# A change to a kernel

A Trainium2 kernel in Tile. Each change is traced through the code before it is run; then its result is given, and at the end why.

## The inputs

From the reference program:

~~~python
D_MODEL = 1024
BATCH = 1
SEQ = 256
DEPTH = 1
CHUNK = 64
Q_BLOCK = 128
TOKEN_BLOCK = 128
EPS = 1e-6
SB_HEADS = 8
SB_HEAD_DIM = 64
SB_WIDTH = SB_HEADS * SB_HEAD_DIM
MLA_HEADS = 8
MLA_NOPE_DIM = 64
MLA_ROPE_DIM = 32
MLA_QK_DIM = MLA_NOPE_DIM + MLA_ROPE_DIM
MLA_V_DIM = 64
MLA_Q_RANK = 384
MLA_KV_RANK = 256
MLA_WIDTH = MLA_HEADS * MLA_V_DIM
ROPE_THETA = 10000.0
MIX_WIDTH = SB_WIDTH + MLA_WIDTH
IN_SPLITS = (SB_WIDTH, 2 * SB_WIDTH, 3 * SB_WIDTH,
             3 * SB_WIDTH + MLA_Q_RANK,
             3 * SB_WIDTH + MLA_Q_RANK + MLA_KV_RANK)
IN_PROJ_WIDTH = 3 * SB_WIDTH + MLA_Q_RANK + MLA_KV_RANK + MLA_ROPE_DIM
PEER_HEADS = 8
PEER_N_KEYS = 128
PEER_N_EXPERTS = PEER_N_KEYS * PEER_N_KEYS
PEER_KEY_DIM = 256
PEER_HALF_DIM = PEER_KEY_DIM // 2
PEER_TOPK = 16
DEPTH_2 = 2
GRID_W = 64
CTX_LEN = 256
FOURIER_WIDTH = D_MODEL // 4
FOURIER_GROUPS = 4
FOURIER_GROUP_DIM = FOURIER_WIDTH // FOURIER_GROUPS
DIFF_WIDTH = D_MODEL - FOURIER_WIDTH
def setup_inputs(seed=0):
    out = dict(first_inputs(seed))
    for name, value in second_inputs(seed + 1).items():
        if name != "x":
            out[name + "_2"] = value
    return out
def setup_inputs(seed=0):
    import zlib
    import numpy as np
    out = dict(_drawn_inputs(seed))
    spreads = {}
    factors = {'cq_norm': 5.559,
     'ckv_norm': 3.715,
     'q_norm': 4.879,
     'k_norm': 4.94,
     'sb_out_norm': 4.996,
     'mla_out_norm': 5.003,
     'ffn_norm': 8.0,
     'peer_w_q': 4.932,
     'peer_sub_keys': 4.917,
     'peer_u': 5.431,
     'peer_v': 4.919,
     'mix_norm_g_2': 2.792,
     'ev_lambda_q2_2': 8.0,
     'ev_lambda_k2_2': 8.0,
     'ev_subln_g_2': 25.98,
     'od_pw1_b_2': 43.292,
     'od_dw_b_2': 34.499,
     'od_ln_g_2': 91.336,
     'od_ln_b_2': 200.0,
     'od_pw2_b_2': 156.907,
     'ada_b_2': 3.474,
     'ffn_norm_g_2': 8.0,
     'ev_lambda_q1_2': 6.025,
     'ev_lambda_k1_2': 3.77}
    for name, (base, spread) in spreads.items():
        noise = np.random.default_rng([zlib.crc32(name.encode()), seed]).standard_normal(out[name].shape)
        drawn = base * np.exp(spread * noise) if base else spread * noise
        out[name] = __import__('jax').numpy.asarray(drawn.astype(out[name].dtype))
    for name, factor in factors.items():
        out[name] = (out[name] * factor).astype(out[name].dtype)
    return out
~~~

## The kernel

This version passes the check below. Parts that the changes do not touch are left out, as marked.

~~~python
import math
from contextlib import ExitStack
import numpy as np
import concourse.bass as bass
import concourse.tile as tile
from concourse import mybir
F32 = mybir.dt.float32
F32R = mybir.dt.float32r
BF16 = mybir.dt.bfloat16
F16 = mybir.dt.float16
I32 = mybir.dt.int32
U32 = mybir.dt.uint32
# ... lines 13 to 17 left out
D = 1024
T = 256
KD = D // P
# ... lines 21 to 26 left out
NKEYS = 128
# ... lines 28 to 31 left out
TAPS = 31
U = KD * T
PE_TAPS = (7, 7, 7, 7, 7, 8, 12, 14)
DIAG = [sum(PE_TAPS[:j]) for j in range(KD)]
POOL_TAPS = (11, 11, 11, 11, 11, 10, 6, 5)
EARLY = 40
# ... lines 38 to 70 left out
def _vec_layout():
    at = 0
    for name, n in (
# ... lines 74 to 77 left out
        ("dw_b", 8), ("ln_g", 8), ("ln_b", 8), ("pw2_b", 8), ("final_g", 8), ("dw_w", 8 * TAPS),
# ... lines 79 to 85 left out
GROUP_STARTS = ("ident", "nones", "ct")
def _constants():
# ... lines 88 to 101 left out
    put("ident", np.eye(P))
# ... lines 103 to 137 left out
SETS = {
    AF.Silu: "silu_and_others", AF.Sin: "silu_and_others", AF.Exp: "natural_log_exp_and_others",
    AF.Ln: "natural_log_exp_and_others", AF.Gelu: "gelu_and_others", AF.Sigmoid: "sigmoid_and_others",
# ... lines 141 to 144 left out
class Tensor:
# ... lines 146 to 152 left out
    def transpose(self, out, x, ident):
        self.us += (P + 5) / 2400 * 2
        self.wait()
        return self.engine.transpose(out, x, ident)
# ... lines 157 to 186 left out
    def add(self, name):
        self[name] = max(self.pe.us, self.pe.last) + HOP
# ... lines 189 to 220 left out
class Norm:
# ... lines 222 to 236 left out
    def mm(self, part=None):
        own = max(1, self.own)
        groups = [[0, min(2, self.kc)]] + [[self.at(j), self.pairs[j][1] - self.pairs[j][0]] for j in range(own, len(self.pairs))]
        for i, (at, n) in enumerate(groups):
# ... lines 241 to 244 left out
            for k in range(n):
                self.net.pe.matmul(self.ps, self.net.con("ones"), self.s[:, at, k], start=(i == 0 and k == 0), stop=(i == len(groups) - 1 and k == n - 1))
    def rstd(self):
        net = self.net
        net.act(self.r, self.ps, AF.Ln, scale=1.0 / (self.kc * P), bias=net.eps)
        net.act(self.r, self.r, AF.Exp, scale=-0.5)
# ... lines 251 to 275 left out
class Pre:
    def __init__(self, net, x, gain, shift, raw, s, r, h, func=AF.Exp, raws=RAW, own=3):
# ... lines 278 to 280 left out
        self.rhi = net.arena(raw, KD, self.W, dt=F32R)
        self.rlo = net.arena(raw + n, KD, self.W, dt=F32R)
# ... lines 283 to 290 left out
    def pair(self, j, eng=None, sq=True):
        nc = self.net.nc
        for k in (2 * j, 2 * j + 1):
            nc.scalar.activation(self.rhi[:, k, :T], self.x[:, k], AF.Copy, scale=self.gain(k))
# ... lines 295 to 299 left out
    def tile(self, hi=None, lo=None):
        net = self.net
        if self.i == 0:
# ... lines 303 to 308 left out
            self.gen = self.norm.write(self.gain, hi or net.hh, lo or net.hl, self.h, self.shift)
        self.i += 1
        if self.i <= self.raws:
            return self.ahead.pop(0) if self.ahead else net.tile_t(self.rhi, self.rlo, n=self.W), True
        for _ in self.gen:
            pass
        return net.tile_t(hi or net.hh, lo or net.hl), False
# ... lines 316 to 345 left out
    def into(self, out, ps, raw, scale=None):
        nc = self.net.nc
        if raw:
            nc.vector.tensor_tensor(out, ps[:, :T], self.r, op=ALU.mult)
            if scale is not None:
                nc.vector.tensor_scalar(out, out, scale, None, op0=ALU.mult)
            for _ in range(self.rate[min(self.i, len(self.rate)) - 1]):
                self.write()
        else:
            self.net.copy(out, ps, **({} if scale is None else {"scale": scale}))
# ... lines 356 to 364 left out
class Net:
# ... lines 366 to 388 left out
    def arena(self, at, *dims, dt=F32):
        return self.place(at, *dims, dt=dt)
# ... lines 391 to 400 left out
            t = [self.at_free[len(self.at_free) - 4 + i] for i in range(n)]
            d = 0.2 if None in t else max(t) - self.pe.us
            if d <= 0:
                return
            yield d
    def table(self, func):
        group = SETS[func]
        if group != self.act_set:
            self.nc.scalar.preload_act_table_set(group)
            self.act_set = group
    def act(self, out, in_, func, **kw):
        self.table(func)
        return self.nc.scalar.activation(out, in_, func, **kw)
    def copy(self, out, in_, **kw):
        self.nc.scalar.activation(out, in_, AF.Copy, **kw)
    def bc(self, ap, n):
        return ap.unsqueeze(1).to_broadcast([ap.shape[0], n, ap.shape[1]])
    def vec(self, name, k=0, n=1, rows=P):
        at = VEC[name][0] + k
        return self.vecs[:rows, at:at + n]
    def con(self, name, rows=P, cols=None):
        at, n = CON[name]
        g = max(i for i in range(3) if GROUPS[i] <= at)
        at -= GROUPS[g]
        return self.cons[g][:rows, at:at + (cols or n)]
    def load_consts(self, g, t):
        lo, hi = GROUPS[g], GROUPS[g + 1]
        self.nc.sync.dma_start(t[:, :hi - lo], self.a["consts"][:, lo:hi])
        self.cons[g] = t
    def plan(self):
        a, w = self.a, []
        add = lambda name, cut, *idx: w.append((a[name][idx] if idx else a[name], cut))
        for i in range(6):
            add("w_in", 512, i)
        for i in range(4):
            add("w_sbv", 512, i)
        for kind, i in MAINS:
            if kind == "k":
                add("w_ukn", 512)
            elif kind == "v":
                add("w_ukv_v", 512)
            elif kind == "m":
                add("w_uq", 512, i)
            else:
                add("w_in", 512, 6 + i)
                add("w_in", 512, 10 + i)
        for name in ("w_om", "w_os"):
            for i in range(4):
                add(name, 512, i)
        for i in range(16):
            add("w_pq", 512 if i < 6 else 0, i)
# ... lines 452 to 458 stand in the diff
            add("ev_v", 512, 0, i)
        for i in range(DHEADS):
            add("ev_qkf", 512, DHEADS + i)
        for i in range(4):
            add("ev_v", 512, 1, i)
        for i in range(2):
            add("ev_qkf", 512, 2 * DHEADS + i)
        for i in range(KD):
            add("ev_out", 512, (i + 6) % KD)
# ... lines 468 to 477 stand in the diff
                    add("pw1", PWCUT, KD + j)
                for i in range(KD):
                    add("pw2", 512, i)
        self.w = w
        self.los = 1
        self.w_used = self.w_lo = self.w_hi = self.w_load = self.w_done = 0
        self.raw, self.highs, self.lows = {}, {}, {}
    def halves(self, i, n):
        return (slice(0, n // 2), slice(n // 2, n)) if i == 0 else (slice(0, n),)
    def _load(self):
        i = self.w_load
        if i < len(self.w):
            assert i < self.w_done + RING
            ap = self.w[i][0]
            self.raw[i] = self.place(18 * U + i % RING * D, ap.shape[1])
            for s in self.halves(i, ap.shape[1]):
                self.nc.sync.dma_start(self.raw[i][:, s], ap[:, s])
            self.w_load += 1
    def _hi(self):
        i = self.w_hi
        if i < len(self.w):
            while self.w_load <= i:
                self._load()
            src = self.raw[i]
            hi = self.t(self.wpool, [P, D], F32R, tag="wh", bufs=WHS)[:, :src.shape[1]]
            for s in self.halves(i, src.shape[1]):
                self.copy(hi[:, s], src[:, s])
            self.highs[i] = hi
            self.w_hi += 1
    def _lo(self):
        i = self.w_lo
        if i < len(self.w):
            while self.w_hi <= i:
                self._hi()
            src, hi = self.raw.pop(i), self.highs[i]
            n = src.shape[1]
            lo = self.place(18 * U + i % RING * D, n, dt=F32R)
            self.lo(lo, src, hi, n * self.w[i][1] // D // 32 * 32)
            self.lows[i] = lo
            self.w_lo += 1
    def next_w(self, ahead=True, open=0):
        i = self.w_used
        self.w_used += 1
        self.w_done = i - open
        while self.w_load < min(len(self.w), self.w_done + RING):
            self._load()
        while self.w_lo <= i:
            self._lo()
        if ahead:
            while self.w_hi < min(len(self.w), i + WHS - 1):
                self._hi()
# ... lines 529 to 539 left out
    def split(self, hi, lo, src, cut=None, hi_dve=False):
        if hi_dve:
            self.nc.vector.tensor_copy(hi, src)
        else:
            self.copy(hi, src)
        self.lo(lo, src, hi, cut)
# ... lines 546 to 561 left out
    def tile_t(self, xhi, xlo, ks=tuple(range(KD)), n=T, m=P, tag="mm"):
        w = self.next_w()
        ps = self.bank(tag)
        self.gemm_t(ps[:m, :n], w, 0, m, P, ks, xhi, xlo)
        return ps[:m, :n]
# ... lines 567 to 571 left out
    def acc_part(self, acc, w, ch, cl, k, low, start, stop):
# ... lines 573 to 576 left out
        if low:
            self.pe.matmul(o, vl[:, s], ch, start=False, stop=stop and k % 2 == 1)
        else:
            self.pe.matmul(o, vh[:, s], ch, start=start and k % 2 == 0, stop=False)
            self.pe.matmul(o, vh[:, s], cl, start=False, stop=False)
    def acc_steps(self, acc, w, ch, cl, first=False):
        for k in range(KD):
            self.acc_part(acc, w, ch, cl, k, False, first, False)
            if k == 5:
                yield
        for k in range(KD):
            self.acc_part(acc, w, ch, cl, k, True, False, False)
# ... lines 589 to 602 left out
    def run(self, upto=99):
        nc, ctx, a = self.nc, self.ctx, self.a
        self.placed, self.base = {}, -(-nc._sbuf_addr_for_side("left") // 32) * 32
        nc.alloc_sbuf_tensor("slab", [P, 18 * U + RING * D], F32)
# ... lines 607 to 612 left out
        self.hh = self.place(16 * U, KD, T, dt=F32R)
        self.hl = self.place(17 * U, KD, T, dt=F32R)
# ... lines 615 to 640 left out
    def rope_tables(self):
        nc = self.nc
        W = T // 4
        x, q = (self.arena(11 * U + i * 5 * W, 5, W) for i in range(2))
        ang, x1, tm, acc, pos = (self.arena(11 * U + (10 + i) * W, W) for i in range(5))
        pos = pos.bitcast(I32)
        hp = self.arena(11 * U + 15 * W, 1)
        nc.sync.dma_start(pos, self.a["positions"])
        yield
        rc = self.con("rope")
        magic = 12582912.0
        two_pi = 2.0 * math.pi
        def rnd(dst, src, scale):
            nc.vector.tensor_scalar(dst, src, scale, magic, op0=ALU.mult, op1=ALU.add)
# ... lines 655 to 674 left out
        for i, c in enumerate(pieces(m, 8, 4)):
# ... lines 676 to 688 left out
        for g in range(4):
            r, ts = slice(32 * g, 32 * g + 32), slice(g * W, (g + 1) * W)
            self.act(self.sinE[64:96, ts], acc[r], AF.Sin)
            self.act(self.cosE[64:96, ts], tm[r], AF.Sin, scale=-1.0, bias=hp[r])
# ... lines 693 to 698 left out
    def first_mixer(self, ctx):
        nc, a, ar = self.nc, self.a, self.arena
        sp = self.pool("As", 1, ctx=ctx)
        hh, hl = self.hh, self.hl
# ... lines 703 to 716 left out
        pre = Pre(self, self.xT, lambda k: self.vec("attn_norm", k), None, 0, ar(13 * U, 3, 2, T), r, scratch, raws=5)
# ... lines 718 to 741 left out
        for i, x in enumerate((qe, ke)):
            at = CON["mask"][0] + i * T
            nc.sync.dma_start(x[QR:], self.bc(a["consts"][QR:, at:at + T], HEADS))
        pk = self.tile_t(hh, hl, m=QR)
        self.copy(kpe[64:QR], pk[64:QR])
        nc.sync.dma_start(km[64:QR], self.bc(kpe[64:QR], HEADS))
        wq = nq.write(lambda k: self.vec("cq_norm", k), cqh, cql, scratch)
        wk = nk.write(lambda k: self.vec("ckv_norm", k), ckvh, ckvl, scratch[:, 4:])
# ... lines 750 to 752 left out
        pv = [self.bank("at") for _ in range(2)]
        for i in range(4):
            wh, wl = self.next_w()
            for kk in range(2):
                k = 2 * i + kk
                ws = slice(kk * 512, (kk + 1) * 512)
                for g in range(2):
                    ts = slice(g * P, (g + 1) * P)
                    self.mm3_n(pv[g], hh[:, k, ts], hl[:, k, ts], wh[:, ws], wl[:, ws], k == 0, k == KD - 1)
# ... lines 762 to 769 left out
        def qk(i):
            for x, scale in ((q2, 0.125), (k2, None)):
                ps = self.bank()
                w = self.next_w()
                for n, _ in enumerate(self.steps_t(ps[:, :T], w, 0, P, P, range(KD), hh, hl)):
                    if n == 11:
                        yield
                self.copy(x[:, i], ps[:, :T], **({} if scale is None else {"scale": scale}))
# ... lines 778 to 780 left out
        def main():
            for g in range(2):
                self.copy(v2[:, g], pv[g])
            self.freed(2, 3)
            for kind, p in MAINS:
# ... lines 786 to 797 left out
                elif kind == "v":
                    for g in range(2):
                        ps = self.bank()
                        ts = slice(g * P, (g + 1) * P)
                        for k in range(2):
                            ws = slice(k * 512, (k + 1) * 512)
                            self.mm3_n(ps, ckvh[:, k, ts], ckvl[:, k, ts], w[0][:, ws], w[1][:, ws], k == 0, k == 1)
                        self.copy(vm[:, g], ps)
                        yield
                    done.add("vm")
                else:
# ... lines 809 to 811 left out
                    self.copy(qm[:, 2 * p:2 * p + 2].rearrange("p a t -> p (a t)"), ps[:QR])
# ... lines 813 to 823 left out
        def add(j, ps, r, eng=nc.vector):
            t = ar(10 * U + 1024 + j % 2 * 512, 2, T)
            xs = self.xT[:, 2 * j:2 * j + 2]
            nc.vector.tensor_tensor(t, ps, self.bc(r, 2), op=ALU.mult)
            eng.tensor_tensor(xs, xs, t, op=ALU.add)
        def prep(n, name, x, at, j):
            n.sq(j)
            for c in (2 * j, 2 * j + 1):
                nc.scalar.activation(mh[:, at + c], x[:, c], AF.Copy, scale=self.vec(name, c))
            yield
            for c in (2 * j, 2 * j + 1):
                nc.vector.scalar_tensor_tensor(ml[:, at + c], x[:, c], self.vec(name, c), mh[:, at + c].bitcast(F32), op0=ALU.mult, op1=ALU.subtract)
            yield
        def scale(n):
# ... lines 838 to 846 left out
        self.keys = ar(6 * U, 16, NKEYS)
        tasks = []
        for p in range(4):
            for i, (n, which, x) in enumerate((("k", "k_norm", km), ("q", "q_norm", qm))):
# ... lines 851 to 856 left out
        tasks.append(Task("mla", scale(nm), [("mp", 0), ("mp", 1)]))
# ... lines 858 to 861 left out
        tasks.append(Task("sb", scale(ns), [("sp", 0), ("sp", 1)]))
# ... lines 863 to 865 left out
        self.pre = Pre(self, self.xT, lambda k: self.vec("ffn_norm", k), None, 14 * U, ar(13 * U, 4, 2, T), ar(12 * U + 1024, T), None, raws=5, own=0)
# ... lines 867 to 875 left out
    def stick(self, sp, q2, k2, v2, sbo, h):
        nc = self.nc
        nones, ntri = self.con("nones"), self.con("ntri")
# ... lines 879 to 887 left out
        nc.vector.tensor_tensor(z, ps[:, :384], self.con("neg"), op=ALU.add)
# ... lines 889 to 894 left out
        else:
            nc.scalar.activation(e, z, AF.Abs)
            self.act(e, e, AF.Exp, scale=-1.0)
# ... lines 898 to 919 left out
    def qk_norm(self, sq, which, x, p, ext):
# ... lines 921 to 930 left out
        self.pe.matmul(ps[:QR], self.con("ones", QR, QR), sq, start=True, stop=True)
        self.act(sq, ps[:QR], AF.Ln, scale=1.0 / QK, bias=self.eps[:QR])
        self.act(sq, sq, AF.Exp, scale=-0.5)
        yield
        nc.vector.scalar_tensor_tensor(xs, xs, self.vec(which, rows=QR), sq, op0=ALU.mult, op1=ALU.mult)
        for o, i in ((slice(64, 96), slice(96, P)), (slice(96, QR), slice(64, 80))):
            nc.vector.tensor_tensor(v3(sq[o]), ext[i, 2 * p:2 * p + 2], self.bc(self.sinE[i], 2), op=ALU.mult)
        yield
        r = slice(64, QR)
        nc.gpsimd.tensor_tensor(v3(xs[r]), v3(xs[r]), self.bc(self.cosE[r], 2), op=ALU.mult)
        nc.gpsimd.tensor_tensor(xs[r], xs[r], sq[r], op=ALU.add)
    def mla(self, sp, qm, km, vm, mlo, h):
        nc = self.nc
        r = slice((h % 2) * 64, (h % 2 + 1) * 64)
        sc = QK ** -0.5
        reg = (slice(0, P), slice(P, 384))
        mx = self.t(sp, [P, 4], tag="mx", bufs=MLAS)
        z = self.t(sp, [P, 4], tag="mz", bufs=MLAS)
        e = self.t(sp, [P, 384], tag="me", bufs=MLAS)
        yield from self.free_at()
        ps, i = self.at()
        for g in range(2):
            self.pe.matmul(ps[:, reg[g]], qm[:, h, g * P:(g + 1) * P], km[:, h, :(g + 1) * P], start=True, stop=True)
        yield
        for g in range(2):
            nc.vector.tensor_reduce(mx[:, g:g + 1], ps[:, reg[g]], axis=AX.X, op=ALU.max)
        nc.vector.tensor_scalar(mx[:, 2:4], mx[:, 0:2], -sc, None, op0=ALU.mult)
        yield
        for g in range(2):
            self.act(e[:, reg[g]], ps[:, reg[g]], AF.Exp, scale=sc, bias=mx[:, 2 + g:3 + g], accum_out=z[:, g:g + 1])
        self.freed(i)
        yield
        nc.vector.reciprocal(z[:, 2:4], z[:, 0:2])
        for g in range(2):
            nc.vector.tensor_scalar(e[:, reg[g]], e[:, reg[g]], z[:, 2 + g:3 + g], None, op0=ALU.mult)
        yield
        yield from self.free_at()
        pt, i = self.at()
        for o, s in ((0, 0), (P, P), (T, T)):
            self.pe.transpose(pt[:, o:o + P], e[:, s:s + P], self.con("ident"))
        yield
        if "e" in OFFA:
            nc.vector.tensor_copy(e, pt[:, :384])
        else:
            self.copy(e, pt[:, :384])
        self.freed(i)
        yield
        yield from self.free_at()
        po, i = self.at()
        self.pe.matmul(po[r, :T], vm[:, 0, h * 64:(h + 1) * 64], e[:, :T], start=True, stop=False)
        self.pe.matmul(po[r, P:T], vm[:, 1, h * 64:(h + 1) * 64], e[:, T:384], start=False, stop=True)
        yield
        nc.vector.tensor_copy(mlo[r, h // 2], po[r, :T])
        self.freed(i)
# ... lines 985 to 991 stand in the diff
        at = 7 * U
        def carve(*dims):
            nonlocal at
            v = self.arena(at, *dims)
            at += int(np.prod(dims))
            assert at <= 13 * U
            return v
        c2 = ctx.enter_context(ExitStack())
        sp = self.pool("Bs", 1, ctx=c2)
        NQ = T // 4
        slots = (self.t(sp, [P, NQ, 2, 4, 2], F16, tag="slots"), self.t(sp, [P, T, 2], F16, tag="highs"), self.t(sp, [P, T], tag="rest"))
        keys = self.keys
        pre.rate = RATEB
        pre.h = carve(KD, T)
        sc = carve(2, 16, NKEYS)
        pq = [carve(T) for _ in range(3)]
        sel = [Select(self, carve, sc[:, g]) for g in range(2)]
        def finish(i):
            ps = self.bank("at")
            for g in range(2):
                self.pe.matmul(ps[:, g * P:(g + 1) * P], pq[i % 3][:, g * P:(g + 1) * P], keys[:, i], start=True, stop=True)
            self.copy(sc[:, :, i], ps[:, :T].rearrange("p (g n) -> p g n", g=2))
        for i in range(16):
            ps = pre.tile()
            pre.into(pq[i % 3], *ps)
            if i > 1:
                finish(i - 2)
            if i > 3:
                for g in range(2):
                    sel[g].row(i - 4)
        finish(14)
        finish(15)
        def selection():
            for i in (12, 13, 14, 15):
                for g in range(2):
                    sel[g].row(i)
                yield
            for g in range(2):
# ... lines 1030 to 1036 stand in the diff
            pass
        split, quads, late = EARLY, 0, []
        def gelu(i, ps):
            nonlocal split
            n = 4 * quads
            if n > 0:
                g1 = self.t(sp, [P, T], tag="g1", bufs=GELUS)
                self.act(g1[:, :n], ps[:, :n], AF.Gelu)
                late.append((C(i)[:, :n], g1[:, :n]))
            if n < T:
                self.act(C(i)[:, n:], ps[:, n:], AF.Gelu)
            split = i + 1
        def gelu_times():
            while late:
                c, g = late.pop()
                nc.vector.tensor_tensor(c, c, g, op=ALU.mult)
        def mid():
            ready, step = None, 0
            for i in range(EARLY, NKEYS - 1):
                w = self.next_w(False)
                ps = self.bank()[:, :T]
                for n, _ in enumerate(self.steps_t(ps, w, 0, P, P, range(KD), hh, hl)):
                    step += 1
                    if step % MIDSTEP == 0:
                        yield
                    if n == HN:
                        self._hi()
                    if n == LN:
                        self._lo()
                    if n == GELUN:
                        gelu_times()
                    if ready is not None and n == GN:
                        gelu(*ready)
                        ready = None
                ready = (i, ps)
            gelu(*ready)
            gelu_times()
        mg = mid()
        def steps(n):
            for _ in range(n):
                next(mg, None)
        for g in range(2):
            sel[g].weigh()
        iota = self.t(sp, [P, P], F16, tag="iota")
        nc.vector.tensor_copy(iota, self.con("iota"))
        steps(PRE[0])
        for g in range(2):
            sel[g].place(slots, g)
        keyed, highs, lows = slots
        pairs = lambda v: v.unsqueeze(2).to_broadcast([P, v.shape[1], P // 2, 2])
        def one_hots(b):
            if b >= NQ:
                return
            oh = self.t(sp, [P, 3, 4, P], F16, tag="oh", bufs=OHBUFS)
            split2 = lambda v: v.rearrange("p (k e) -> p k e", e=2)
            two = oh[:, 0:2].rearrange("p c t (k e) -> p (c t) k e", e=2)
            nc.vector.tensor_tensor(two, split2(iota).unsqueeze(1).to_broadcast([P, 8, P // 2, 2]), pairs(keyed[:, b].rearrange("p c t e -> p (c t) e")), op=ALU.is_equal)
            four = lambda c: oh[:, c].rearrange("p t (k e) -> p t k e", e=2)
            nc.vector.tensor_tensor(four(2), four(0), pairs(highs[:, 4 * b:4 * b + 4]), op=ALU.mult)
            ahead.append(oh)
        def low(b):
            if b >= NQ:
                return
            oh = ahead[b - done]
            for j in range(4):
                nc.scalar.activation(oh[:, 0, j], oh[:, 0, j], AF.Copy, scale=lows[:, 4 * b + j:4 * b + j + 1])
        ahead = []
        done = 0
        for b in range(OHBUFS - 1):
            one_hots(b)
        steps(PRE[1])
        for b in range(OHBUFS - 2):
            low(b)
        for b in range(NQ):
            low(b + OHBUFS - 2)
            one_hots(b + OHBUFS - 1)
            oh = ahead.pop(0)
            done += 1
            ps = self.bank("at")
            for j in range(4):
                for c in (2, 0):
                    self.pe.matmul(ps[:, j * P:(j + 1) * P], oh[:, 1, j], oh[:, c, j], start=c == 2, stop=c == 0)
            steps(MIDS[0])
            pv = ps.rearrange("p (t i) -> p i t", t=4)
            ts = slice(4 * b, 4 * b + 4)
            nc.vector.tensor_tensor(CA[:, :split, ts], CA[:, :split, ts], pv[:, :split], op=ALU.mult)
            if split < NKEYS:
                self.copy(CA[:, split:, ts], pv[:, split:])
            quads += 1
            steps(MIDS[1])
        for _ in mg:
            pass
        def tile_u(i):
            ps = self.tile_t(hh, hl)
            g1 = self.t(sp, [P, T], tag="g1", bufs=GELUS)
            self.act(g1, ps, AF.Gelu)
            nc.vector.tensor_tensor(C(i), C(i), g1, op=ALU.mult)
        self.los = 2
        acc = [self.bank("at") for _ in range(4)]
# ... lines 1136 to 1142 stand in the diff
        cg = None
        for i in range(NKEYS):
            ch, cl = ahead.pop(0)
            if i + 2 < NKEYS:
                ahead.append(coef(i + 2))
            if i == NKEYS - 2:
                for _ in ada:
                    pass
                self.pre = Pre(self, self.xT, *self.modulation(0, 0, 0), 0, self.arena(11 * U, 3, 2, T), self.arena(11 * U + 1536, T), self.place(16 * U, KD, T), raws=DRAW)
            if i == NKEYS - 2:
                self.los = 1
                self.acc_last(acc, [(ch, cl), ahead.pop(0)])
                break
            self.acc_t(acc, self.next_w(), ch, cl, i == 0)
            if i == 2:
                c2.close()
                sp = self.pool("Cs", 1, ctx=ctx)
                cs = [self.t(sp, [P, D], tag=f"cs{v}") for v in range(2)]
                for v, name in enumerate(("c", "c_ctx")):
                    nc.sync.dma_start(cs[v], a[name].to_broadcast([P, D]))
            if i == 6:
                for v in range(2):
                    self.act(cs[v], cs[v], AF.Silu)
                self.table(AF.Exp)
                ada = self.ada(0, [self.t(sp, [P, D], tag=f"adaw{i}") for i in range(2)], cs, self.arena(0, D))
            if i > 8 and i % 5 < 3:
                next(ada, None)
            if i == 64:
                cg = self.context()
            if cg is not None and i % 2 == 1:
                next(cg, None)
            if i == 110:
                nc.gpsimd.tensor_copy(self.arena(5120, D), cs[0])
        for k in range(4):
            xs = self.xT[:, 2 * k:2 * k + 2].rearrange("p a t -> p (a t)")
            nc.vector.scalar_tensor_tensor(xs, acc[k], 1 / WSCALE, xs, op0=ALU.mult, op1=ALU.add)
            self.pre.pair(k)
    def ada(self, layer, ws, cs, junk=None):
        nc = self.nc
        at = 0
        def load():
            nonlocal at
            if at < 48:
                nc.sync.dma_start(ws[at % len(ws)], self.a["ada"][layer, at])
                at += 1
        for _ in range(len(ws) - 1):
            load()
        yield
        for m in range(48):
            load()
            w = ws[m % len(ws)]
            for v in range(2 if layer == 0 and m < 16 else 1)[::-1]:
                nc.vector.scalar_tensor_tensor(w if v == 0 else junk, w, 1.0, cs[v], op0=ALU.mult, op1=ALU.mult, accum_out=self.mods[:, layer, m, v:v + 1])
                yield
            if m % 8 == 7:
                for v in range(2 if layer == 0 and m < 16 else 1):
                    o = self.mods[:, layer, m - 7:m + 1, v]
                    nc.vector.tensor_tensor(o, o, self.vec(f"ada_b{layer}", m - 7, 8), op=ALU.add)
    def modulation(self, i, layer, which, v=0):
        nc = self.nc
        A = self.modA[:, i]
        m = self.mods[:, layer, :, v]
        base = 24 * which
        nc.vector.tensor_scalar(A, m[:, base + 8:base + 16], 1.0, None, op0=ALU.add)
        nc.vector.tensor_tensor(A, A, self.vec(("mix%d" if which == 0 else "ffn%d") % layer, 0, 8), op=ALU.mult)
        return lambda k: A[:, k:k + 1], lambda k, n=1: m[:, base + k:base + k + n]
    def gate_add(self, layer, which, k, src):
        g = self.mods[:, layer, 24 * which + 16 + k, 0:1]
        self.nc.vector.scalar_tensor_tensor(self.xT[:, k], src, g, self.xT[:, k], op0=ALU.mult, op1=ALU.add)
    def context(self):
        nc, ar = self.nc, self.arena
# ... lines 1214 to 1227 left out
    def diff(self, ctx):
        nc, a, ar, pre = self.nc, self.a, self.arena, self.pre
# ... lines 1230 to 1236 left out
        mh, ml = self.hh, self.hl
# ... lines 1238 to 1241 left out
        self.steps = self.ada(1, [ar(14 * U + i * D, D) for i in range(3)], [ar(5120, D)])
# ... lines 1243 to 1245 left out
        def rope(x):
            t1 = self.t(sp, [P, T], tag="praw", bufs=2)
            for i in range(4):
                r, o = slice(32 * i, 32 * i + 32), slice(32 * (i ^ 1), 32 * (i ^ 1) + 32)
                nc.vector.tensor_tensor(t1[o], x[r], self.con("asin")[r], op=ALU.mult)
            nc.gpsimd.tensor_tensor(x, x, self.con("acos"), op=ALU.mult)
            nc.gpsimd.tensor_tensor(x, x, t1, op=ALU.add)
        def lambdas():
            nc.vector.tensor_tensor(lam[:, 0:2], self.vec("lq1", 0, 2), self.vec("lk1", 0, 2), op=ALU.mult)
            yield
            ps = self.bank("at")
            self.pe.matmul(ps[:, :2], self.con("ones"), lam[:, 0:2], start=True, stop=True)
# ... lines 1258 to 1261 left out
            nc.vector.tensor_scalar(gs, self.vec("subln"), 1.0 - lam_init, None, op0=ALU.mult)
# ... lines 1263 to 1265 left out
        for i in range(DHEADS):
# ... lines 1267 to 1271 left out
            else:
                self.copy(qT[:, i], src)
# ... lines 1274 to 1278 left out
        def values(half, tag):
            pv = [self.bank(tag) for _ in range(4)]
            for i in range(4):
                wh, wl = self.next_w()
                for kk in range(2):
                    k = 2 * i + kk
                    ws = slice(kk * 384, (kk + 1) * 384)
                    for g in range(4):
                        ts = slice(g * P, (g + 1) * P)
                        self.mm3_n(pv[g][:, :384], dhh[:, k, ts], dhl[:, k, ts], wh[:, ws], wl[:, ws], k == 0, k == KD - 1)
                    yield
            for g in range(4):
                self.copy(vN[:, g, half * 384:(half + 1) * 384], pv[g][:, :384])
# ... lines 1292 to 1294 left out
        def key(i):
            w = self.next_w()
            ps = self.bank()
            for n, _ in enumerate(self.steps_t(ps, w, 0, P, P, range(KD), dhh, dhl)):
                if n % 6 == 5 and n < 23:
                    yield
            self.copy(kT[i], ps)
            done.add(("kc", i))
            yield
        def turn(i):
# ... lines 1305 to 1309 left out
            for c, r in enumerate(half):
                self.copy(ks[r, c], k[r])
                self.copy(qs[r, c], q[r])
            yield
            for c, r in enumerate(half):
# ... lines 1315 to 1318 left out
        for n, _ in enumerate(values(0, "at")):
# ... lines 1320 to 1328 left out
        def main():
            for i in range(1, DHEADS):
                for n, _ in enumerate(key(i)):
# ... lines 1332 to 1335 left out
            for i in range(2):
                self.copy(fT[:, i], self.tile_t(lh, ll))
# ... lines 1338 to 1345 left out
        def pair(b):
# ... lines 1347 to 1352 left out
            self.pe.matmul(ps, self.con("ones"), s, start=True, stop=True)
            yield
            self.act(s, ps, AF.Ln, scale=1.0 / P, bias=self.eps)
            self.freed(i)
            self.act(s, s, AF.Exp, scale=-0.5)
# ... lines 1358 to 1361 left out
            self.split(f2(mh), f2(ml), o, cut=T)
# ... lines 1363 to 1377 left out
    def residual(self, acc, layer, which):
        for j in range(4):
            for k in (2 * j, 2 * j + 1):
                self.gate_add(layer, which, k, acc[k // 2][:, (k % 2) * T:(k % 2 + 1) * T])
            self.pre.pair(j)
    def diff_unit(self, sp, h, g, parts, aT, lam, done):
        nc = self.nc
        slot = self.slots.pop()
        e = self.arena(slot * 1024, 2, 512) if slot < 2 else self.t(sp, [P, 2, 512], tag=f"de{slot}", bufs=1)
# ... lines 1387 to 1405 left out
        for c in range(2):
            self.act(e[:, c], ps[c], AF.Exp, scale=0.125, bias=mx[:, 2 + c:3 + c], accum_out=z[:, c:c + 1])
# ... lines 1408 to 1416 left out
        for s in range(4):
            self.pe.transpose(pt[:, s * P:(s + 1) * P], e[:, 0, s * P:(s + 1) * P], self.con("ident"))
# ... lines 1419 to 1421 left out
        self.copy(aT[h][:, :, g * P:(g + 1) * P], pt.rearrange("p (s t) -> p s t", s=4))
        self.freed(i)
        self.slots.append(slot)
    def diff_out(self, h, vN, aT, oT):
# ... lines 1426 to 1431 left out
        self.copy(oT[:, h], po[:, :T])
        self.freed(i)
    def fourier(self, fw, fT, m, an, mh, ml):
        nc = self.nc
        for j in range(2):
            ps = self.bank()
            for x, name in enumerate(("cc", "sc")):
                self.pe.matmul(ps[:, x * P:(x + 1) * P], self.con(name), fw[:, j], start=True, stop=True)
            self.copy(m[:, j].rearrange("p x e -> p (x e)"), ps[:, :T])
        yield
        for j in range(2):
            for g in range(2):
                ps = self.bank()
                for x in range(2):
                    self.pe.matmul(ps[:, x * P:(x + 1) * P], fT[:, j, g * P:(g + 1) * P], m[:, j, x], start=True, stop=True)
                self.copy(an[:, j, 2 * g:2 * g + 2].rearrange("p x e -> p (x e)"), ps[:, :T])
            yield
        for j in range(2):
            ps = self.bank()
            n = 0
            for g in range(2):
                for x, name in enumerate(("ct", "st")):
                    tab = self.con(name)[:, g * T:(g + 1) * T]
                    self.pe.matmul(ps[:, :T], an[:, j, 2 * g + x], tab, start=(n == 0), stop=(n == 3))
                    n += 1
            y = self.arena(U + 1024 + j * T, T)
            self.copy(y, ps[:, :T])
            self.split(mh[:, 6 + j], ml[:, 6 + j], y)
            yield
    def ffn(self, ctx, layer):
        nc, a, ar, pre = self.nc, self.a, self.arena, self.pre
        sp = self.pool("Es", 1, ctx=ctx)
        diag = self.diag = [ar(3 * U + i * P, P) for i in range(sum(PE_TAPS))] if layer == 0 else None
        steps = self.steps
        self.los = 1
        acc = [self.bank("at") for _ in range(4)]
        cs = []
        for f in range(NF + 1):
            if f < NF:
                p1, b1 = pre.scaled(*pre.tile(), sp)
                s = self.t(sp, [P, T], tag="fs", bufs=2)
                self.act(s, p1, AF.Silu, **({} if b1 is None else {"bias": b1}))
                p3, b3 = pre.scaled(*pre.tile(), sp)
                if b3 is None:
                    nc.vector.tensor_tensor(s, s, p3, op=ALU.mult)
                else:
                    nc.vector.scalar_tensor_tensor(s, p3, b3, s, op0=ALU.add, op1=ALU.mult)
            if layer == 0 and f >= 2:
                next(steps, None)
            if f == NF:
                self.acc_last(acc, cs[-2:])
            elif 0 < f < NF - 1:
                self.acc_t(acc, self.next_w(), *cs[-1], f == 1)
# ... lines 1485 to 1498 stand in the diff
        if layer == 0:
            self.pre = Pre(self, self.xT, *self.modulation(3, 1, 0), 15360, ar(19664, 3, 2, T), ar(21200, T), ar(21504, KD, T), AF.Sigmoid, 5)
            self.residual(acc, layer, 1)
            return
        POOLED = (1, 3, 5)
        out, xg, r = ar(3 * U, KD, T), ar(4 * U, 3, T), ar(4 * U + 768, T)
        n = Norm(self, self.xT, KD, ar(4 * U + 1024, 5, 2, T), r, own=0)
        for j in range(4):
            for k in (2 * j, 2 * j + 1):
                self.gate_add(layer, 1, k, acc[j][:, (k % 2) * T:(k % 2 + 1) * T])
            n.sq(j)
            n.mm(j)
        for i, k in enumerate(POOLED):
            self.copy(xg[:, i], self.xT[:, k], scale=self.vec("final_g", k))
        n.rstd()
        for k in range(KD):
            if k in POOLED:
                nc.gpsimd.tensor_tensor(out[:, k], xg[:, POOLED.index(k)], r, op=ALU.mult)
            else:
                nc.vector.scalar_tensor_tensor(out[:, k], self.xT[:, k], self.vec("final_g", k), r, op0=ALU.mult, op1=ALU.mult)
            if k % 2 == 1:
                nc.sync.dma_start(a["out"][:, k - 1:k + 1], out[:, k - 1:k + 1])
    def conformer(self, ctx):
        nc, a, ar, pre = self.nc, self.a, self.arena, self.pre
        sp = self.pool("Gs", 1, ctx=ctx)
        hh, hl, diag, steps = self.hh, self.hl, self.diag, self.steps
        y = ar(23552, KD, T)
        gb = self.t(sp, [P, KD], tag="gbias")
        self.los = 2
        half = TAPS // 2
        W = T + TAPS - 1
        stat = self.bank("at")
        us = [ar(27648 + i * 288, 288)[:, :W] for i in range(3)]
        taps = [ar(i * 3072, 12, T) for i in range(2)]
        for u in us:
            nc.gpsimd.memset(u[:, :half], 0.0)
            nc.gpsimd.memset(u[:, half + T:], 0.0)
        dw = lambda j, k: self.vec("dw_w", j * TAPS + k)
        pc, pt, second = {}, {}, {}
        def conv_pe(j):
            pc[j] = self.bank()
            for k in range(PE_TAPS[j]):
                self.pe.matmul(pc[j][:, :T], diag[DIAG[j] + k], us[j % 3][:, k:k + T], start=(k == 0), stop=(k == PE_TAPS[j] - 1))
        def conv_pool(j):
            p, u, n = taps[j % 2], us[j % 3], POOL_TAPS[j]
            for i in range(n):
                k = TAPS - n + i
                kw = {"bias": self.vec("dw_b", j)} if i == 0 else {}
                nc.scalar.activation(p[:, i], u[:, k:k + T], AF.Identity if i == 0 else AF.Copy, scale=dw(j, k), **kw)
            while n > 1:
                h = n // 2
                nc.gpsimd.tensor_tensor(p[:, :h], p[:, :h], p[:, n - h:n], op=ALU.add)
                n -= h
            pt[j] = p[:, 0]
        def conv(j):
            u, acc = us[j % 3], y[:, j]
            second[j] = b = self.t(sp, [P, T], tag="gb", bufs=2)
            for i, k in enumerate(range(PE_TAPS[j], TAPS - POOL_TAPS[j])):
# ... lines 1557 to 1572 left out
        nc.gpsimd.tensor_tensor(gb, self.mods[:, 1, 16:24, 0], self.vec("pw2_b", 0, KD), op=ALU.mult)
        def mean(j):
            self.pe.matmul(stat[:, :T], self.con("ones"), y[:, j], start=(j == 0), stop=(j == 2))
# ... lines 1576 to 1579 left out
        def total(b, e):
            for k in range(b, e):
                for out, x in zip(sums, (y, sq)):
                    self.pe.matmul(out, self.con("ones"), x[:, k], start=(k == 0), stop=(k == KD - 1))
        def bias(k):
            nc.scalar.activation(self.xT[:, k], self.xT[:, k], AF.Identity, bias=gb[:, k:k + 1])
        for j in range(KD + 1):
# ... lines 1587 to 1590 left out
            if j < KD:
                pa, ba = pre.scaled(*pa, sp)
                if ba is not None:
                    nc.vector.tensor_tensor(ba, ba, self.vec("pw1_b", j), op=ALU.add)
                pg, bg = pre.scaled(*pre.tile(), sp)
                if bg is not None:
                    nc.vector.tensor_tensor(bg, bg, self.vec("pw1_b", KD + j), op=ALU.add)
                s = self.t(sp, [P, T], tag="gsg", bufs=2)
                self.act(s, pg, AF.Sigmoid, bias=self.vec("pw1_b", KD + j) if bg is None else bg)
                if j == 0:
                    pre.write()
                if j == 6:
                    self.copy(c, stat[:, :T], scale=1.0 / (3 * P))
# ... lines 1604 to 1606 left out
                nc.vector.scalar_tensor_tensor(us[j % 3][:, half:half + T], pa, self.vec("pw1_b", j) if ba is None else ba, s, op0=ALU.add, op1=ALU.mult)
# ... lines 1608 to 1641 left out
        nc.scalar.activation(d2, sums[0], AF.Square, scale=1.0 / D)
        nc.vector.scalar_tensor_tensor(r, sums[1], 1.0 / D, d2, op0=ALU.mult, op1=ALU.subtract)
        self.copy(d, sums[0], scale=1.0 / D)
        self.act(r, r, AF.Ln, bias=self.eps)
        self.act(r, r, AF.Exp, scale=-0.5)
# ... lines 1647 to 1650 left out
        for k in range(KD + 1):
            if k < KD:
                nc.vector.tensor_tensor(y[:, k], y[:, k], r, op=ALU.mult)
                self.act(y[:, k], y[:, k], AF.Silu, scale=self.vec("ln_g", k), bias=self.vec("ln_b", k))
            if k > 0:
                nc.vector.tensor_copy(hh[:, k - 1], y[:, k - 1])
                self.lo(hl[:, k - 1], y[:, k - 1], hh[:, k - 1])
        for k in range(KD):
            if k < KD - 2:
                self.acc_t(acc, self.next_w(), hh[:, k], hl[:, k], k == 0)
# ... lines 1661 to 1665 left out
        self.acc_last(acc, [(hh[:, k], hl[:, k]) for k in (KD - 2, KD - 1)])
        self.residual(acc, 1, 0)
class Select:
# ... lines 1669 to 1688 left out
    def rest(self):
# ... lines 1690 to 1703 left out
        for c in range(2):
# ... lines 1705 to 1709 left out
            v.tensor_tensor(oh, self.net.con("iota", cols=TOPK).unsqueeze(1).to_broadcast(S3), self.pf.unsqueeze(2).to_broadcast(S3), op=ALU.is_equal)
# ... lines 1711 to 1724 left out
    def place(self, slots, g):
# ... lines 1726 to 1728 left out
        for i in range(3):
            self.net.pe.transpose(pt[:, i * P:(i + 1) * P], self.flat[:, i], self.net.con("ident"))
        ts = slice(g * P, (g + 1) * P)
# ... lines 1732 to 1734 left out
        nc.vector.tensor_scalar(highs[:, ts], w.unsqueeze(2).to_broadcast([P, P, 2]), WSCALE, None, op0=ALU.mult)
        nc.vector.scalar_tensor_tensor(lows[:, ts], w, WSCALE, highs[:, ts, 0], op0=ALU.mult, op1=ALU.subtract)
# ... lines 1737 to 1752 left out
def _layout(i):
# ... lines 1754 to 1779 left out
    put("dw_w", i["od_dw_w_2"][0].T.reshape(KD, P, TAPS).transpose(1, 0, 2).reshape(P, KD * TAPS))
# ... lines 1781 to 1783 left out
    kpe = _rows(np.concatenate([np.zeros((64, D), w.dtype), w[:, 2176:].T])).T
# ... lines 1785 to 1791 left out
    f["w_os"] = i["w_o"][0][:512].reshape(4, P, D)
    f["w_om"] = np.ascontiguousarray(i["w_o"][0][512:].reshape(4, P, 4, 2, P).transpose(2, 1, 3, 0, 4).reshape(4, P, D))
    f["w_pq"] = _pack_t(i["peer_w_q"][0])
    f["keys"] = np.ascontiguousarray(i["peer_sub_keys"][0].transpose(3, 1, 0, 2).reshape(P, 16, NKEYS))
    f["peer_u"] = np.ascontiguousarray(i["peer_u"][0].reshape(NKEYS, NKEYS, KD, P).transpose(0, 3, 2, 1).reshape(NKEYS, P, D))
    f["peer_v"] = np.ascontiguousarray(i["peer_v"][0].reshape(NKEYS, NKEYS, D))
    f["c"] = i["c_2"].reshape(1, D)
    f["c_ctx"] = i["c_ctx_2"].reshape(1, D)
    f["ada"] = np.ascontiguousarray(i["ada_w_2"].transpose(0, 2, 1).reshape(2, 48, P, D))
# ... lines 1801 to 1809 left out
    f["ev_out"] = i["ev_w_out_2"][0].reshape(KD, P, D)
    f["w1"] = np.stack([_pack_t(i["ffn_w1_2"][l]) for l in range(2)])
    f["w3"] = np.stack([_pack_t(i["ffn_w3_2"][l]) for l in range(2)])
    f["w2"] = np.ascontiguousarray(i["ffn_w2_2"].reshape(2, NF, P, D))
    f["pw1"] = _pack_t(i["od_pw1_w_2"][0])
    f["pw2"] = i["od_pw2_w_2"][0].reshape(KD, P, D)
    return f
def kernel(**inputs):
# ... lines 1818 to 1831 left out
    return np.ascontiguousarray(o.transpose(2, 1, 0).reshape(1, T, D))
~~~

## The check

Each version is built for the chip and then run in the instruction-level simulator with its race detector on. The run must end, and the outputs must be finite and agree with the reference within bounds. A version can fail by a data race, a semaphore race, a deadlock, NaN or inf, wrong values, a read of memory that it has not written, or a refusal by the build. The simulator fills memory that was never written with NaN and refuses most reads of bytes that still belong to an earlier tile. Tile gives a tile its slot at its first write; tiles of one tag take their slots in the order in which the code first writes them, while other ready work may be reordered; a deadlock over slots is found when the kernel is built.

## Change 1, to the kernel above

~~~diff
--- before.py
+++ after.py
@@ -452,7 +452,7 @@
         for i in range(NKEYS):
             add("peer_u", 0 if i < EARLY else D, i)
         for i in range(NKEYS):
-            add("peer_v", 448, i)
+            add("peer_v", D, i)
         for i in range(DHEADS):
             add("ev_qkf", 512, i)
         for i in range(4):
@@ -468,10 +468,10 @@
         for layer in range(2):
             for f in range(NF + 1):
                 if f < NF:
-                    add("w1", 640, layer, f)
-                    add("w3", 640, layer, f)
+                    add("w1", D, layer, f)
+                    add("w3", D, layer, f)
                 if f > 0:
-                    add("w2", 640, layer, f - 1)
+                    add("w2", D, layer, f - 1)
             if layer == 0:
                 for j in range(KD):
                     add("pw1", PWCUT, j)
@@ -985,7 +985,7 @@
     def peer(self, ctx):
         nc, a = self.nc, self.a
         hh, hl, pre = self.hh, self.hl, self.pre
-        CA = self.arena(0, NKEYS, T)
+        CE, CA = self.arena(0, EARLY, T), self.arena(0, NKEYS, T)
         def C(i):
             return CA[:, i]
         cp = self.pool("B", 1, ctx=ctx)
@@ -1030,7 +1030,7 @@
                 yield from sel[g].rest()
         sg = selection()
         for i in range(EARLY):
-            self.act(C(i), self.tile_t(hh, hl), AF.Gelu)
+            self.act(CE[:, i], self.tile_t(hh, hl), AF.Gelu)
             for _ in range(2):
                 next(sg, None)
         for _ in sg:
@@ -1136,7 +1136,7 @@
         def coef(i):
             ch = self.t(sp, [P, T], F32R, tag="oh", bufs=OHBUFS) if i < 3 else self.arena((i - 3) * T, T, dt=F32R)
             cl = self.arena(i * T, T, dt=F32R)
-            self.split(ch, cl, C(i), hi_dve=True)
+            self.split(ch, cl, C(i))
             return ch, cl
         ahead = [coef(0), coef(1)]
         tile_u(NKEYS - 1)
@@ -1485,14 +1485,14 @@
             if f < NF:
                 gh = self.t(sp, [P, T], F32R, tag="fgh", bufs=2)
                 gl = self.t(sp, [P, T], F32R, tag="fgl", bufs=2)
-                self.split(gh, gl, s, hi_dve=True)
+                self.split(gh, gl, s)
                 cs.append((gh, gl))
             for _ in range((2, 3, 0, 0)[min(f, 3)]):
                 pre.write()
             if layer == 0 and 2 <= f < NF:
                 for q in range((f - 2) * len(diag) // (NF - 2), (f - 1) * len(diag) // (NF - 2)):
                     j = max(j for j in range(KD) if DIAG[j] <= q)
-                    nc.gpsimd.tensor_scalar(diag[q], self.con("ident"), self.vec("dw_w", j * TAPS + q - DIAG[j]), None, op0=ALU.mult)
+                    self.copy(diag[q], self.con("ident"), scale=self.vec("dw_w", j * TAPS + q - DIAG[j]))
                 next(steps, None)
             if f == NF - 1:
                 self.table(AF.Exp)
~~~

### Trace

1. The diff, hunk by hunk.
- Hunk 1, `plan`: the cut of `peer_v` goes from 448 to `D`; it feeds `self.lo(lo, src, hi, n * self.w[i][1] // D // 32 * 32)` in `_lo`, on the ring at `18 * U + i % RING * D`.
- Hunk 2, `plan`: the cuts of `w1`, `w3`, `w2` go from 640 to `D`; same call.
- Hunk 3, `peer`: a new view `CE = self.arena(0, EARLY, T)` beside `CA = self.arena(0, NKEYS, T)`, both fp32 at offset 0.
- Hunk 4: the first 40 Gelu outputs go to `CE[:, i]` instead of `C(i)`, which is `CA[:, i]`.
- Hunk 5, `coef`: `hi_dve=True` is dropped, so `ch` (F32R; tag "oh" for i < 3, arena after) is written by ScalarE.
- Hunk 6, `ffn`: the same for `gh` (tag "fgh"), and `diag[q]` is written by `self.copy` with a `[P, 1]` scale instead of a GpSimd `tensor_scalar`.

2. Hunks 1 and 2. For `peer_v` with n = 1024 the old cut is 1024·448 // 1024 // 32 · 32 = 448 and the new one is 1024; for the FFN weights 640 becomes 1024. Does `lo` accept a cut equal to the full width, or does it issue an empty instruction for the remainder? The body of `lo` is left out. One printed call that reaches the same boundary is `add("peer_u", 0 if i < EARLY else D, i)`, which gives cut = n for 88 weights, and cut 0 for the first 40. Those run through the same `_lo` line with n = 1024. So both ends of the range are already arguments of that function with the same shapes, and the cut only divides the columns between two writers. Ring slot, sizes and `w_done` are untouched.

3. Hunks 3 and 4, addresses. `CE[:, i]` covers elements i·256 to (i+1)·256 from offset 0, as `CA[:, i]` does: i = 0 gives 0..255, i = 20 gives 5120..5375, i = 39 gives 9984..10239. `CE` ends at 40·256 = 10240 = 5·U with U = 2048. The bytes are the same as before, and no space is added, since both are placements over `slab`.

4. Who writes rows 0..39 under the name `CA`? `arena` returns `self.place(at, *dims, dt=dt)`, and `run` sets `self.placed, self.base = {}, ...` from `nc._sbuf_addr_for_side("left")` before `nc.alloc_sbuf_tensor("slab", ...)`. That reads as a cache of tensors placed at raw addresses. The body of `place` is left out, so whether shapes (40, 256) and (128, 256) at offset 0 give one handle or two is not printed. After the change the writers of `CA` are: `self.act(C(i)[:, n:], ps[:, n:], AF.Gelu)` for i from 40 up, `self.copy(CA[:, split:, ts], pv[:, split:])` with `split` ≥ 40, and the in-place multiplies. None of the pure writes touches rows 0..39.

5. The first read. In the loop over `b`, trip b = 0 has `ts = slice(0, 4)` and runs `nc.vector.tensor_tensor(CA[:, :split, ts], CA[:, :split, ts], pv[:, :split], op=ALU.mult)`. `split` starts at 40 and has grown through `steps(PRE[0])`, `steps(PRE[1])`, `steps(MIDS[0])`. Rows 0..39 of the input were last written through `CE`, on ScalarE. Trips b = 32 and b = 63 read columns 128..131 and 252..255 of the same rows, also written only through `CE`. Two questions follow: is the read ordered after the write, and is it accepted under another name?

6. Is a read under another name refused? The printed kernel holds cases where bytes change name. In `_lo`, `lo = self.place(18 * U + i % RING * D, n, dt=F32R)` overlays `self.raw[i]`, written and then read as `lo`; each name is read only after a write through that name. In `coef`, `cl = self.arena(i * T, T, dt=F32R)` overlays `C(i)`, again written before read under its own name, while later rows of `CA` stay readable. One printed case reads across names: `nc.gpsimd.tensor_copy(self.arena(5120, D), cs[0])` in `peer` and `[ar(5120, D)]` in `diff`, but both calls have equal offset and shape, which a cache in `self.placed` serves with one handle. `self.pre` is given `self.place(16 * U, KD, T)` in F32 over `self.hh` in F32R, a separate write target. No printed line reads bytes written under a different shape. The dictionary `placed` has its purpose in returning the same handle for the same arguments, which points to differing arguments yielding differing handles.

7. Ordering of that read. The overlays of step 6 need write-after-read order between names: `cl` overwrites `C(i)` after `ch` was copied from it, and `ch` at (i−3)·T overwrites the `cl` of i−3 that TensorE read. That requires dependence tracking across overlapping placements. Independently, the b = 0 multiply also reads rows 40..split−1, written under `CA` by ScalarE Gelus coded after the 40 early ones. Where at least one such row exists, a wait on ScalarE covers the earlier writes provided they stay earlier in its queue; the Trainium skill, "PSUM — Partial Sum Buffer", states that queue is strict FIFO. A race is the lesser risk. What remains is ownership: the simulator refuses most reads of bytes that still belong to an earlier tile, and rows 0..39 belong to `CE` when `CA` reads them.

8. Hunk 5. `self.copy(hi, src)` is an `AF.Copy` activation to an F32R output; `_hi` issues the same form into the F32R "wh" tile, so the operand type is one ScalarE takes here. For i = 3, `ch` is elements 0..255, the place of `cl` for i = 0; for i = 127 it is 124·256 onward. Source and destination do not overlap. `lo` reads `hi` across engines as in the `fourier` split. Tag "oh" tiles for i = 0, 1, 2 are first written in code order; their releases depend on TensorE reads of weights whose highs `_hi` codes on ScalarE, so a slot cycle would need `OHBUFS` below 3, and its value is left out.

9. Hunk 6. Tag "fgh" has 2 slots; `gh` for f is written after `acc_t` of f−1 is coded, and at f = NF−1 both `cs[-2:]` are live, which two slots hold. The slot reused at f was read by `acc_t` coded at f−1, ahead of the copy. `diag[q] = ident · w` by a Copy with pointer scale matches the form in `conv_pool`, `scale=dw(j, k)` with `AF.Copy`; both operands are fp32 in SBUF over 128 partitions. The Trainium skill, "ScalarE: Activation LUTs", lists copy in every table set, so the active Silu set serves it. Σ`PE_TAPS` = 69 tiles span 6144..14975, unchanged.

10. Weighing. Hunks 1, 2, 5 and 6 move work between engines with legal operands and unchanged addresses. The doubtful access is the read of `CA[:, :split, ts]` at b = 0, whose rows 0..39 have no writer under that name after hunk 4. If the two views are distinct tensors, as `self.placed` indicates, this occurs on every schedule and precedes everything in hunks 5 and 6; a refused read ranks first and a race second. If `place` slices one tensor, the version passes. The forecast is a read of bytes still held by `CE`.

Verdict before the run: it reads memory that it has not written, or goes out of bounds (chance of passing: 30 in 100).

### Result

The version read memory that it had not written, or went out of bounds.

~~~text
RuntimeError: Attempt to read data for sbuf tensor a69_1707 (id: 156) accessed memory that's potentially conflicting with
  - a68_1706 (line 387, 
~~~

## Trying a fix

Step 10 found this fault: a read through `CA` of rows written only through `CE`. The message refuses a read of a69_1707 as conflicting with a68_1706, likely `CA` and `CE`, placed in that order; it is cut after "(line 387,". The first 40 Gelu outputs must again be written through `C(i)`.

~~~diff
--- before.py
+++ after.py
@@ -986,5 +986,5 @@
         nc, a = self.nc, self.a
         hh, hl, pre = self.hh, self.hl, self.pre
-        CE, CA = self.arena(0, EARLY, T), self.arena(0, NKEYS, T)
+        CA = self.arena(0, NKEYS, T)
         def C(i):
             return CA[:, i]
@@ -1031,5 +1031,5 @@
         sg = selection()
         for i in range(EARLY):
-            self.act(CE[:, i], self.tile_t(hh, hl), AF.Gelu)
+            self.act(C(i), self.tile_t(hh, hl), AF.Gelu)
             for _ in range(2):
                 next(sg, None)
~~~

With `CE` gone, rows 0..39 are written and read under the one name `CA`, as in the version that passed, so the refused read has no second owner. The cuts and the ScalarE copies of the change stay. They keep addresses and operand types, but the first fault stopped the run before they were checked: a slot cycle over "oh" or "fgh", or a left-out detail of `lo` at full cut, remains a smaller risk. Chance of passing: 88 in 100.

The patched version passed the check.

The pass confirms the named lines. Removing `CE` cures the fault and adds no order. It gives up hunks 3 and 4 and keeps the rest, which the passing run tested together and not hunk by hunk; the patched version was not run on a chip. "placed in that order" has the order wrong: the line places `CE` first and `CA` second, which fits a68 and a69. "must again be written through `C(i)`" is too strong: readers could take rows 0..39 from `CE` if `CA` were placed from row 40 on, so that the two do not overlap; that was not run. "a slot cycle" was no open risk: the build finds one, and the build preceded the refused read.

## Why change 1 failed

The rule comes from the check, not from a skill page: the simulator refuses most reads of bytes that still belong to an earlier tile. Before the change, `self.act(C(i), ...)` wrote the early rows through `CA` itself, which protected the multiply.

On a chip the addresses are right, so harm would need a missing wait between the two names. That depends on left-out lines (not run on a chip).

The trace in hindsight. Steps 4 and 5 found the read without a writer under `CA`; step 7 decided it. Step 6 guessed, from `self.placed`, that differing shapes give differing handles, with `place` left out; the refusal bears that out. Step 5 stated that `split` had grown by the first multiply, which the left-out step counts decide. Step 2 rested on the unseen `lo`, step 8 on the unseen `OHBUFS`. The build of the failing version had already ruled out a slot cycle; the patched version passes with the new cuts, the ScalarE splits and the `diag[q]` copy, which settles the other doubts for the simulator.

The race ranked second in step 10 was not reported. Where tensors placed under different names overlap, Tile orders their accesses in program order, like overlapping accesses to one tensor, so the first write of `CA` follows the writes of `CE`. The multiply at b = 0, which reads and writes `CA`, follows them too. In the patched version writer and reader share `CA`.

To carry over. When a change adds a second `arena` placement, of another shape or offset, over the same bytes and moves writes to it, list for each reader which name last wrote every row it reads. Most reads of rows written only under the other name are refused by the simulator even though the addresses match.
